# A change to a kernel

A Trainium2 kernel in raw Bass. Each change is traced through the code before it is run; then its result is given, and at the end why.

## The inputs

From the reference program:

~~~python
D_MODEL = 1024
BATCH = 1
SEQ = 512
DEPTH = 2
HEAD_DIM = 64
NSA_HEADS = 8
NSA_KV_GROUPS = 2
NSA_HPG = NSA_HEADS // NSA_KV_GROUPS
CMP_LEN = 32
CMP_STRIDE = 16
CMP_HIDDEN = 256
SEL_BLOCK = 64
SEL_TOPK = 16
WINDOW = 512
NSA_QBLOCK = 64
FORCE_BONUS = 1e4
GLA_HEADS = 4
GLA_DK = 32
GLA_DV = 64
GLA_RANK = 16
GLA_TAU = 16.0
GLA_CHUNK = 64
SG_GROUPS = 4
SG_CH = 64
SG_CHUNK = 128
NSA_W = NSA_HEADS * HEAD_DIM
GLA_W = GLA_HEADS * GLA_DV
SG_W = SG_GROUPS * SG_CH
D_MIX = NSA_W + GLA_W + SG_W
KV_W = NSA_KV_GROUPS * HEAD_DIM
IN_SIZES = (NSA_W, KV_W, KV_W, KV_W, KV_W, KV_W, KV_W, NSA_HEADS * 3,
            GLA_HEADS * GLA_DK, GLA_HEADS * GLA_DK, GLA_W, GLA_RANK, GLA_W, 2 * SG_W)
D_IN = sum(IN_SIZES)
D_FF = -(-8 * D_MODEL // (3 * 256)) * 256
ROPE_THETA = 10000.0
NORM_EPS = 1e-6
DEPTH_2 = 1
GRID_W = 64
CTX_LEN = 256
Q_BLOCK = 128
DIFF_HEADS = 4
DIFF_V_DIM = 2 * HEAD_DIM
DIFF_WIDTH = DIFF_HEADS * DIFF_V_DIM
GQA_Q_HEADS = 8
GQA_KV_HEADS = 2
def setup_inputs(seed=0):
    out = dict(first_inputs(seed))
    for name, value in second_inputs(seed + 1).items():
        if name != "x":
            out[name + "_2"] = value
    return out
def setup_inputs(seed=0):
    import zlib
    import numpy as np
    out = dict(_drawn_inputs(seed))
    spreads = {}
    factors = {'attn_norm': 4.719,
     'cmp_pos_k': 8.0,
     'cmp_pos_v': 3.573,
     'gla_b_up': 5.949,
     'gla_norm': 8.0,
     'sg_ln_g': 8.0,
     'sg_ln_b': 8.0,
     'ffn_norm': 4.953,
     'final_norm': 2.759,
     'b_mod_2': 6.382,
     'norm1_g_2': 8.0,
     'norm2_g_2': 8.0,
     'diff_lq1_2': 8.0,
     'diff_lk1_2': 8.0,
     'diff_lq2_2': 5.757,
     'diff_lk2_2': 3.771,
     'diff_subln_g_2': 8.0,
     'gqa_q_norm_g_2': 8.0,
     'gqa_k_norm_g_2': 8.0,
     'peer_wq_2': 3.835,
     'peer_subkeys_2': 3.808,
     'peer_u_2': 4.279,
     'peer_v_2': 3.805,
     'final_norm_g_2': 2.838}
    for name, (base, spread) in spreads.items():
        noise = np.random.default_rng([zlib.crc32(name.encode()), seed]).standard_normal(out[name].shape)
        drawn = base * np.exp(spread * noise) if base else spread * noise
        out[name] = __import__('jax').numpy.asarray(drawn.astype(out[name].dtype))
    for name, factor in factors.items():
        out[name] = (out[name] * factor).astype(out[name].dtype)
    return out
~~~

## The kernel

This version passes the check below. Parts that the changes do not touch are left out, as marked.

~~~python
import itertools
from contextlib import ExitStack
import numpy as np
import concourse.bass as bass
from concourse import mybir
F32 = mybir.dt.float32
F32R = mybir.dt.float32r
BF16 = mybir.dt.bfloat16
U32 = mybir.dt.uint32
ALU = mybir.AluOpType
ACT = mybir.ActivationFunctionType
AX_X = mybir.AxisListType.X
P = 128
D = 1024
KT = D // P
S = 512
ST = S // P
CTX = 256
HD = 64
DEPTH = 2
FF = 2816
FT = FF // P
NC_BLK = (S - 32) // 16 + 1
# ... lines 24 to 28 left out
Z_ROWS = 1280
T_VS, T_VW, T_GV, T_V, T_U, T_GR = 0, 128, 256, 512, 768, 1024
T_COLS = 1280
# ... lines 32 to 39 left out
def sbuf(nc, shape, dt):
    return nc.sbuf_tensor(f"sbuf{next(NAMES)}", shape, dt)
def psum(nc, shape, dt):
    return nc.psum_tensor(f"psum{next(NAMES)}", shape, dt)
class Sems:
    def __init__(self, nc, ctx):
        self.nc, self.ctx = nc, ctx
    def one(self, name, credit=0):
        handle = self.ctx.enter_context(self.nc.semaphore(f"{name}_{next(NAMES)}"))
        self.ctx.callback(self.nc.gpsimd.sem_clear, handle)
        if credit:
            self.nc.gpsimd.sem_inc(handle, credit)
        return handle
    def two(self, name, credit=0):
        return [self.one(name + "0", credit), self.one(name + "1", credit)]
# ... lines 55 to 64 left out
def split_products(nc, acc, kt, w_high, w_low, x_high, x_low, ready=None):
    for k in range(kt):
        if ready:
            ready(k)
        nc.tensor.matmul(acc, w_high(k), x_high(k), start=(k == 0), stop=False)
        nc.tensor.matmul(acc, w_high(k), x_low(k), start=False, stop=False)
        mm = nc.tensor.matmul(acc, w_low(k), x_high(k), start=False, stop=(k == kt - 1))
    return mm
# ... lines 73 to 81 left out
def load_all(nc, moves):
    with ExitStack() as ctx:
        landed = Sems(nc, ctx).one("copies_landed")
        block = ctx.enter_context(nc.Block())
        @block.sync
        def _(sp):
            for dst, src in moves:
                sp.dma_start(dst, src).then_inc(landed, 16)
            sp.wait_ge(landed, 16 * len(moves))
def rmsnorm(nc, C, src, gain, dst, n=S, shift=None, gain_src=None, high=None, low=None, then_load=None,
            src_landed=None, weights=None):
    with ExitStack() as ctx:
        sem = Sems(nc, ctx)
# ... lines 95 to 97 left out
        total = ctx.enter_context(psum(nc, [P, S], F32))
        squared, summed, rooted, inverted, scaled, done, highs, gain_landed = [
            sem.one(x) for x in ("squared", "summed", "rooted", "inverted", "scaled", "norm_done", "highs_made", "gain_landed")]
        block = ctx.enter_context(nc.Block())
        @block.sync
        def _(sp):
            if gain_src is not None:
                sp.dma_start(gain, gain_src).then_inc(gain_landed, 16)
            if then_load is not None:
                then_load(sp)
# ... lines 108 to 123 left out
        def _(pe):
            for k in range(KT):
                pe.wait_ge(squared, k + 1)
                mm = nc.tensor.matmul(total[:, :n], C.ones[:, :], squares[:, k, :n], start=(k == 0), stop=(k == KT - 1))
            mm.then_inc(summed, 1)
# ... lines 129 to 152 left out
def turn_and_project(nc, C, weight, src, x, gate=None):
    with ExitStack() as ctx:
        sem = Sems(nc, ctx)
        w = ctx.enter_context(sbuf(nc, [P, 2, D], F32))
        w_high, w_low = [ctx.enter_context(sbuf(nc, [P, 2, D], F32R)) for _ in range(2)]
        x_high, x_low = [ctx.enter_context(sbuf(nc, [P, KT, S], F32R)) for _ in range(2)]
        ps = ctx.enter_context(psum(nc, [P, 4, S], F32))
        acc = ctx.enter_context(psum(nc, [P, 2, S], F32))
        w_landed = sem.two("w_landed")
        turned, highs, lows, high_done, low_done, mm_done, added = [sem.one(x) for x in (
            "turned", "highs_made", "lows_made", "high_done", "low_done", "mm_done", "added")]
        block = ctx.enter_context(nc.Block())
        @block.sync
        def _(sp):
            for m in range(KT):
                if m >= 2:
                    sp.wait_ge(low_done, m - 1)
                sp.dma_start(w[:, m % 2, :], weight[m]).then_inc(w_landed[m % 2], 16)
# ... lines 171 to 220 left out
    blocks = 6 * D // S // DEPTH
# ... lines 222 to 225 left out
        sem = Sems(nc, ctx)
        w_high, w_low = [ctx.enter_context(sbuf(nc, [P, 2, FT * P], F32R)) for _ in range(2)]
        sums = ctx.enter_context(sbuf(nc, [P, 2, 2, S], F32))
        acc = ctx.enter_context(psum(nc, [P, 2, S], F32))
        total = ctx.enter_context(psum(nc, [P, S], F32))
        high_done, low_done, mm_done, added = [sem.one(x) for x in ("high_done", "low_done", "mm_done", "added")]
        part = lambda h: slice(h * FT * P // 2, (h + 1) * FT * P // 2)
        mod_landed, mixed, summed = sem.two("mod_landed"), sem.one("mixed"), sem.one("mod_summed")
        block = ctx.enter_context(nc.Block())
# ... lines 235 to 274 left out
        def _(act):
            for m in range(KT):
                act.wait_ge(w_landed, 16 * (m + 1))
                if m >= 2:
                    act.wait_ge(mm_done, m - 1)
                for h in range(2):
                    nc.scalar.activation(w_high[:, m % 2, part(h)], w[:, part(h)], ACT.Copy).then_inc(high_done, 1)
# ... lines 282 to 315 left out
    def __init__(self, nc, ctx, weight):
        assert FT % 2 == 0
        self.nc, self.weight = nc, weight
        sem = Sems(nc, ctx)
        self.w = ctx.enter_context(sbuf(nc, [P, 2, KT * P], F32))
        self.w_high, self.w_low = [ctx.enter_context(sbuf(nc, [P, 2, KT * P], F32R)) for _ in range(2)]
        self.w_landed, self.high_done = sem.two("w_landed"), sem.two("high_done")
        self.low_done, self.mm_done = sem.two("low_done", 1), sem.two("mm_done", 1)
    def load(self, sp):
        for j in range(2):
            sp.dma_start(self.w[:, j, :], self.weight[j, 0]).then_inc(self.w_landed[j], 16)
# ... lines 327 to 341 left out
        nc, w, w_high, w_low = self.nc, self.w, self.w_high, self.w_low
        w_landed, low_done, mm_done = self.w_landed, self.low_done, self.mm_done
# ... lines 344 to 358 left out
            def _(sp):
                def body(p, s):
                    for j in range(2):
                        sp.wait_ge(low_done[j], 2 * p + s + 2)
                        sp.dma_start(w[:, j, :], self.weight[j, 2 * p + s + 1]).then_inc(w_landed[j], 16)
                paired(sp, FT - 1, body)
                load_next(sp)
            @block.tensor
            def _(pe):
                def body(p, s):
                    pe.wait_ge(product[s], p + 1)
                    for j in range(2):
                        pe.wait_ge(low_done[j], 2 * p + s + 2)
                        split_products(nc, acc[:, 2 * s + j, :], KT, lambda k: w_high[:, j, k * P:(k + 1) * P],
                                       lambda k: w_low[:, j, k * P:(k + 1) * P], lambda k: h_high[:, k, :],
                                       lambda k: h_low[:, k, :]).then_inc(mm_done[j], 1)
                paired(pe, FT, body)
            @block.scalar
            def _(act):
                def gate(p, s, split_next):
                    split_next(0)
                    act.wait_ge(product[s], p + 1)
                    act.wait_ge(mm_done[0], 2 * p + s + 2)
                    nc.scalar.activation(sig[:, s, :], acc[:, 2 * s, :], ACT.Silu).then_inc(gated[s], 1)
                    split_next(1)
                ahead(act, self.high, gate)
# ... lines 385 to 400 left out
class Item:
    def __init__(self, q, k, v, kind, keys, first_q=False, first_k=False, first_v=False):
# ... lines 403 to 414 left out
    def blocks(self, t):
# ... lines 416 to 418 left out
class Rows:
    def __init__(self, tiles, high, low, n):
        self.tiles, self.high, self.low, self.n = tiles, high, low, n
        self.results, self.used = len(tiles), len(tiles) * KT * P
    def loads(self, w):
        return [(w[:, m * KT * P:(m + 1) * KT * P], tile[0]) for m, tile in enumerate(self.tiles)]
    def finish(self, m):
        return self.tiles[m][1]
class Cols:
    def __init__(self, weight, width, dst, high, low, n):
        self.weight, self.width, self.dst, self.high, self.low, self.n = weight, width, dst, high, low, n
        self.each = min(S // width, n // P)
        self.results, self.used = n // P // self.each, KT * width
# ... lines 432 to 435 left out
class Projection:
    Z = 4
    def __init__(self, nc, ctx, C, units, tables=(None, None, None), tables_landed=None, tables_need=0):
        self.nc, self.C, self.units = nc, C, units
        self.cos, self.sin, self.rot = tables
        self.tables_landed, self.tables_need = tables_landed, tables_need
        self.w = ctx.enter_context(sbuf(nc, [P, 2, max(x.used for x in units)], F32))
        self.w_landed = Sems(nc, ctx).two("w_landed")
        self.need, loaded = [], [0, 0]
        for u, unit in enumerate(units):
            loaded[u % 2] += len(unit.loads(self.w[:, u % 2, :]))
            self.need.append(16 * loaded[u % 2])
# ... lines 448 to 454 stand in the diff
        R = len(results)
        res0 = running([unit.results for unit in units])
        how = [units[u].finish(m) for u, m in results]
        norms, ropes = running(["norm" in x for x in how]), running(["rope" in x for x in how])
        first = lambda r: results[r][1] == 0
        with ExitStack() as ctx:
            sem = Sems(nc, ctx)
            sb = lambda shape, dt=F32: ctx.enter_context(sbuf(nc, shape, dt))
            w_high, w_low = [sb(list(w.shape), F32R) for _ in range(2)]
# ... lines 464 to 466 left out
            acc = ctx.enter_context(psum(nc, [P, 4, S], F32))
            total = ctx.enter_context(psum(nc, [P, 2, S], F32))
            turned = ctx.enter_context(psum(nc, [P, 2, S], F32))
            (high_done, low_done, mm_done, evacuated, squared, summed, rooted, inverted, normed, turn_done, cos_done, sin_done,
             roped) = [sem.one(x) for x in ("high_done", "low_done", "mm_done", "evacuated", "squared", "summed", "rooted",
                                            "inverted", "normed", "turn_done", "cos_done", "sin_done", "roped")]
            stored = [sem.one(f"stored{i}") for i in range(Z)]
            block = ctx.enter_context(nc.Block())
            def place(r):
# ... lines 476 to 479 left out
                rows = slice(m * unit.each * P, (m + 1) * unit.each * P)
# ... lines 481 to 486 left out
            def _(sp):
                def store(r):
# ... lines 489 to 492 left out
                    else:
                        sp.wait_ge(roped, ropes[r] + 1)
                    buffer, dst = place(r)
                    sp.dma_start(dst, buffer).then_inc(stored[r % Z], 16)
                for r in range(R):
                    u = results[r][0]
# ... lines 499 to 510 stand in the diff
            def _(pe):
                def products(r):
                    u, m = results[r]
                    unit, s = units[u], u % 2
# ... lines 515 to 541 left out
                def turn(r):
# ... lines 543 to 550 left out
                        pe.wait_ge(sin_done, i - 1)
                    nc.tensor.matmul(turned[:, i % 2, 0:n], self.rot[:, :], z[:, r % Z, 0:n],
                                     start=True, stop=True).then_inc(turn_done, 1)
# ... lines 554 to 559 stand in the diff
                        turn(r - 2)
            @block.scalar
            def _(act):
                def split(u):
                    used = units[u].used
                    act.wait_ge(self.w_landed[u % 2], self.need[u])
                    if u >= 2:
                        act.wait_ge(mm_done, res0[u - 1])
                    nc.scalar.activation(w_high[:, u % 2, 0:used], w[:, u % 2, 0:used], ACT.Copy).then_inc(high_done, 1)
                def evacuate(r):
                    n, i = width(r), norms[r]
                    act.wait_ge(mm_done, r + 1)
                    if "norm" in how[r]:
                        if i >= 2:
                            act.wait_ge(summed, i - 1)
                        nc.scalar.activation(sq[:, i % 2, 0:n], acc[:, r % 4, 0:n], ACT.Square).then_inc(squared, 1)
                    if r >= Z:
                        act.wait_ge(stored[r % Z], 16 * (r // Z))
                    nc.scalar.activation(z[:, r % Z, 0:n], acc[:, r % 4, 0:n], ACT.Copy).then_inc(evacuated, 1)
                def take_root(r):
# ... lines 580 to 583 left out
                    nc.scalar.activation(root[:, i % 2, 0:n], total[:, i % 2, 0:n], ACT.Sqrt, bias=C.eps[:, 0:1],
                                         scale=1.0 / HD).then_inc(rooted, 1)
                split(0)
                for r in range(R + 1):
                    if r < R:
# ... lines 589 to 594 stand in the diff
            def _(dve):
                def lower(u):
                    used = units[u].used
                    dve.wait_ge(high_done, u + 1)
                    nc.vector.tensor_tensor(w_low[:, u % 2, 0:used], w[:, u % 2, 0:used], w_high[:, u % 2, 0:used].bitcast(F32),
                                            ALU.subtract).then_inc(low_done, 1)
# ... lines 601 to 611 left out
                def rotate(r):
# ... lines 613 to 620 left out
                    dve.wait_ge(turn_done, i + 1)
                    nc.vector.tensor_tensor(t2[:, i % 2, 0:n], turned[:, i % 2, 0:n], self.sin[:, 0:n],
                                            ALU.mult).then_inc(sin_done, 1)
                    dve.wait_ge(cos_done, i + 1)
                    dve.wait_ge(sin_done, i + 1)
                    nc.vector.tensor_tensor(z[:, r % Z, 0:n], t1[:, i % 2, 0:n], t2[:, i % 2, 0:n], ALU.add).then_inc(roped, 1)
                lower(0)
# ... lines 628 to 633 stand in the diff
                        rotate(r - 2)
def warm_up(nc, C, bank):
    for _ in range(WARM):
        nc.tensor.matmul(bank[:, :], C.ident_r[:, :], C.ident_r[:, :].unsqueeze(1).to_broadcast([P, S // P, P]),
                         start=True, stop=True)
def attention(nc, C, items, q_src, k_src, v_src, n_q, n_k, n_v, keypad, dv, out, gates=None, own_mask=None, lam=None,
# ... lines 640 to 646 left out
    RING, LEAD = 3 if side else 4, 2
# ... lines 648 to 655 left out
    with ExitStack() as ctx:
        sem = Sems(nc, ctx)
        sb = lambda shape, dt=F32: ctx.enter_context(sbuf(nc, shape, dt))
# ... lines 659 to 685 left out
        block = ctx.enter_context(nc.Block())
# ... lines 687 to 691 left out
        def _(sp):
            for i in range(N):
# ... lines 694 to 703 left out
                        sp.wait_ge(q_lowered, n - RING + 1)
                    for half in range(2):
                        sp.dma_start(q_in[half * HD:(half + 1) * HD, r, :], q_src(x.q)).then_inc(q_landed[r], 16)
# ... lines 707 to 712 stand in the diff
        def _(pe):
            def raw(i, n):
                x = items[i]
# ... lines 716 to 1018 left out
        def _(pool):
# ... lines 1020 to 1031 left out
            def add(i, u):
# ... lines 1033 to 1037 left out
                nc.gpsimd.tensor_tensor(place, part[:, n % 2, :, :], place, ALU.add).then_inc(added, 1)
            for i in range(min(LEAD + 1, N)):
                lower(i)
            for i in range(N):
                if i + LEAD + 1 < N:
                    lower(i + LEAD + 1)
                if side:
                    for step in range(block0[i], block0[i + 1]):
                        side.pool(pool, step)
                    if i >= LEAD and adds_to(i - LEAD):
                        add(i - LEAD, 0)
                elif adds_to(i):
                    for u in range(HALVES):
                        add(i, u)
# ... lines 1052 to 1200 stand in the diff
        self.nc, self.C, self.A, self.l = nc, C, A, l
        self.zT, self.ztok, self.rank_d, self.out = zT, ztok, rank_d, out
        sem = Sems(nc, ctx)
        sb = lambda shape: ctx.enter_context(sbuf(nc, shape, F32))
# ... lines 1205 to 1218 left out
        self.bank = ctx.enter_context(psum(nc, [P, S], F32))
# ... lines 1220 to 1228 left out
        self.base = [3] + [8 + 6 * n for n in range(8)] + [55]
# ... lines 1230 to 1241 left out
    def load(self, sp):
        A, l, zT, ztok = self.A, self.l, self.zT, self.ztok
        tokens = lambda at, n: ztok[:, at:at + n].rearrange("(t p) c -> p t c", p=P)
        for dst, src in ((self.rank[:, :], self.rank_d), (self.wup[:, :], A["gla_up"][l]), (self.bup[:, :], A["gla_b"][l]),
                         (self.q[:, :], zT[Z_GQ:Z_GQ + P, :]), (self.k[:, :], zT[Z_GK:Z_GK + P, :])):
            sp.dma_start(dst, src).then_inc(self.up_landed, 16)
        for dst, src in ((self.vu, tokens(T_V, 512)), (self.w, A["sg_w"][l]), (self.sbias[:, :], A["sg_b"][l]),
                         (self.lng, A["sg_lng"][l].to_broadcast([P, 256])), (self.lnb, A["sg_lnb"][l].to_broadcast([P, 256])),
                         (self.causal[:, :], A["c_causal"])):
            sp.dma_start(dst, src).then_inc(self.sg_landed, 16)
        for dst, src in ((self.v[:, :, :], tokens(T_GV, 256)), (self.r[:, :, :], tokens(T_GR, 256)),
                         (self.mask[:, :, :], A["c_levels"]), (self.norm[:, :], A["gla_g"][l].to_broadcast([P, HD]))):
# ... lines 1254 to 1257 left out
        nc, H, DK, bank = self.nc, self.H, self.DK, self.bank
# ... lines 1259 to 1296 left out
        nc, C = self.nc, self.C
# ... lines 1298 to 1330 left out
        nc, bank, S_OUT = self.nc, self.bank, slice(768, 1024)
# ... lines 1332 to 1478 left out
        sem = Sems(nc, ctx)
        sb = lambda shape: ctx.enter_context(sbuf(nc, shape, F32))
        b = sb([P, 6 * KT])
        n1s, n2s, l, prod, tot, e = sb([P, KT]), sb([P, KT]), sb([P, 4, HD]), sb([P, 2, HD]), sb([P, 2]), sb([P, 2])
        landed, biased, done, exped = [sem.one(x) for x in ("landed", "biased", "dve_done", "exp_done")]
        block = ctx.enter_context(nc.Block())
        @block.sync
        def _(sp):
            sp.dma_start(b[:, :], bias).then_inc(landed, 16)
            sp.dma_start(n1s[:, :], n1).then_inc(landed, 16)
            sp.dma_start(n2s[:, :], n2).then_inc(landed, 16)
            for i in range(4):
                sp.dma_start(l[:, i, :], lqk[i].to_broadcast([P, HD])).then_inc(landed, 16)
# ... lines 1492 to 1508 left out
        def _(act):
            act.wait_ge(done, 5)
            nc.scalar.activation(e[:, :], tot[:, :], ACT.Exp).then_inc(exped, 1)
def turn(nc, C, count, src, take):
    with ExitStack() as ctx:
        sem = Sems(nc, ctx)
        ps = ctx.enter_context(psum(nc, [P, 4, S], F32))
        turned, taken = sem.one("turned"), sem.one("taken")
        block = ctx.enter_context(nc.Block())
        @block.tensor
        def _(pe):
            for i in range(count):
                if i >= 4:
                    pe.wait_ge(taken, i - 3)
                nc.tensor.transpose(ps[:, i % 4, 0:P], src(i), C.ident[:, :]).then_inc(turned, 1)
        @block.vector
        def _(dve):
            for i in range(count):
                dve.wait_ge(turned, i + 1)
                take(dve, i, ps[:, i % 4, 0:P]).then_inc(taken, 1)
class QueryPicks:
    T, Z, NEAR, KEPT = TOPK, 4, 4, 112
    def __init__(self, nc, ctx, C, A, high, low):
        self.nc, self.C, self.A, self.high, self.low = nc, C, A, high, low
        self.w = ctx.enter_context(sbuf(nc, [P, 2, 2 * KT * P], F32))
        self.w_landed = Sems(nc, ctx).two("w_landed")
    def load(self, sp, h):
        for m in range(2):
            sp.dma_start(self.w[:, h % 2, m * KT * P:(m + 1) * KT * P], self.A["wq"][2 * h + m]
                         ).then_inc(self.w_landed[h % 2], 16)
    def run(self, stream, ids, weights, iota, iota_landed):
        nc, C, A, w, T, Z, KEPT = self.nc, self.C, self.A, self.w, self.T, self.Z, self.KEPT
# ... lines 1541 to 1562 left out
            def _(sp):
                for h in range(PH):
                    if h >= 2:
                        sp.wait_ge(scored, h - 1)
                    for p in range(2):
                        sp.dma_start(kk[:, h % 2, p, :], A["keys"][2 * h + p]).then_inc(keys_landed[h % 2], 16)
                    if h + 2 < PH:
                        sp.wait_ge(low_done, h + 1)
                        self.load(sp, h + 2)
# ... lines 1572 to 1739 left out
RING = 8
# ... lines 1741 to 1743 left out
def peer_experts(nc, C, xT, hT, h_tok, stream, ids, weights, ut, u, v, u_in, y, x_d):
    DENSE = (ST - GT) * P
# ... lines 1746 to 1752 left out
    rows = [(xT, hT)[r // 4][:, r % 4 * 2:r % 4 * 2 + 2, :].rearrange("p k s -> p (k s)") for r in range(RING)]
# ... lines 1754 to 1764 left out
        sem = Sems(nc, ctx)
        sb = lambda shape, dt=F32: ctx.enter_context(sbuf(nc, shape, dt))
        odd = sb([P, D])
        u_high, u_low = sb([P, 2, D], F32R), sb([P, 2, D], F32R)
        h_high, h_low = sb([P, KT, DENSE], F32R), sb([P, KT, DENSE], F32R)
# ... lines 1770 to 1783 left out
        turned, copied, high_made, low_made, one_made, equal_made, parts_made, gates_begun, gates_made, gates_taken, a_made, gelu_done, w_made, y_made = [sem.one(x) for x in (
            "picks_turned", "picks_copied", "high_made", "low_made", "one_made", "equal_made", "parts_made", "gates_begun", "gates_made", "gates_taken", "a_made", "gelu_done", "w_made", "y_made")]
# ... lines 1786 to 1789 left out
        block = ctx.enter_context(nc.Block())
# ... lines 1791 to 2047 left out
    xT=(D, S), gains1=(DEPTH, P, KT), gains2=(DEPTH, P, KT), gain_end=(P, KT),
    w_fm=(DEPTH, Z_ROWS // P, P, D), w_tm=(DEPTH, D, T_COLS), w_small=(DEPTH, P, KT, 40),
    cw1=(DEPTH, 2, P, 16, 256), cw2=(DEPTH, 2, P, 2, HD), cpos=(DEPTH, 2, P, 16),
# ... lines 2051 to 2061 left out
def build(nc, A, out, stop=None):
    with ExitStack() as ctx:
        sb = lambda shape, dt=F32: ctx.enter_context(sbuf(nc, shape, dt))
        dram = lambda name, shape: nc.dram_tensor(name, shape, F32).ap()
# ... lines 2066 to 2071 left out
        with ExitStack() as c2:
            sem = Sems(nc, c2)
            landed, made, cond_landed = sem.one("consts_landed"), sem.one("consts_made"), sem.one("cond_landed")
# ... lines 2075 to 2078 left out
            def _(sp):
                for dst, name in ((C.ident, "c_ident"), (C.ones64, "c_ones64"), (mask_q, "c_mask_q"),
                                  (mask_k, "c_mask_k")):
                    sp.dma_start(dst[:, :], A[name]).then_inc(landed, 16)
                sp.dma_start(cond[:, :, :], A["cvec"]).then_inc(cond_landed, 16)
            @block.scalar
            def _(act):
                act.wait_ge(cond_landed, 16)
                nc.scalar.activation(C.cond[:, :, :], cond[:, :, :], ACT.Silu)
            @block.vector
            def _(dve):
# ... lines 2090 to 2092 left out
                nc.vector.tensor_copy(C.ident_b[:, :], C.ident[:, :]).then_inc(made, 1)
                nc.vector.tensor_copy(C.ident_r[:, :], C.ident[:, :]).then_inc(made, 1)
                nc.vector.tensor_copy(C.mask_q[:, :], mask_q[:, :]).then_inc(made, 1)
                nc.vector.tensor_copy(C.mask_k[:, :], mask_k[:, :]).then_inc(made, 1)
                nc.vector.tensor_scalar(C.neg_ident[:, :], C.ident[:, :], -1.0, None, ALU.mult).then_inc(made, 1)
        xT, hT, mod = sb([P, KT, S]), sb([P, KT, S]), sb([P, 6 * KT, 2])
# ... lines 2099 to 2103 left out
def store_x(nc, xT, hT, out, stop):
    moves = [(out[k * P:(k + 1) * P, :], (xT if stop == "b1" else hT)[:, k, :]) for k in range(KT)]
    load_all(nc, moves)
def block1(nc, A, C, xT, hT, mod, keep):
    dram = lambda name, shape: nc.dram_tensor(name, shape, F32).ap()
    zT, ztok = dram("zT", (Z_ROWS, S)), dram("ztok", (S, T_COLS))
# ... lines 2110 to 2120 stand in the diff
                gain, cos, sin, rot = sb([P, KT]), sb([P, S]), sb([P, S]), sb([P, P])
                h_high, h_low = sb([P, KT, S], F32R), sb([P, KT, S], F32R)
                tables_landed = Sems(nc, c2).one("tables_landed")
                ends = [("rope", roped[at:at + P, :]) for at in (0, 128, 256, 384)]
                ends += [("plain", zT[Z_KC:Z_KC + P, :]), ("plain", zT[Z_VC:Z_VC + P, :])]
# ... lines 2126 to 2152 stand in the diff
            def k_src(k):
                b, g = k // 2, k % 2
                return roped[krow[b] + g * HD:krow[b] + (g + 1) * HD, :] if b else kc_d[g]
# ... lines 2156 to 2159 left out
            attention(nc, C, items, lambda h: roped[h * HD:(h + 1) * HD, :], k_src, v_src, 8, 6, 6, S, HD, heads,
                      gates=gates, own_mask=(cmp_q, cmp_k), side=side)
            c2.close()
            turn_and_project(nc, C, A["w_out"][l], heads, xT)
        with ExitStack() as ctx:
            a_high, a_low = [ctx.enter_context(sbuf(nc, [P, FT, S], F32R)) for _ in range(2)]
            w_down, down_landed = ctx.enter_context(sbuf(nc, [P, FT * P], F32)), Sems(nc, ctx).one("w_down_landed")
            with ExitStack() as c2:
                gain, h_high, h_low = [c2.enter_context(sbuf(nc, *x)) for x in (([P, KT], F32), ([P, KT, S], F32R),
# ... lines 2169 to 2180 left out
def block2(nc, A, C, xT, hT, mod):
    dram = lambda name, shape: nc.dram_tensor(name, shape, F32).ap()
# ... lines 2183 to 2185 left out
    with ExitStack() as ctx:
# ... lines 2187 to 2190 left out
        with ExitStack() as c2:
            sb2 = lambda shape, dt=F32: c2.enter_context(sbuf(nc, shape, dt))
            cos, sin, rot, gqg, gkg = sb2([P, S]), sb2([P, S]), sb2([P, P]), sb2([P, 1]), sb2([P, 1])
            h_high, h_low = sb2([P, KT, S], F32R), sb2([P, KT, S], F32R)
# ... lines 2195 to 2368 left out
~~~

## The check

Each version is built for the chip and then run in the instruction-level simulator with its race detector on. The run must end, and the outputs must be finite and agree with the reference within bounds. A version can fail by a data race, a semaphore race, a deadlock, NaN or inf, wrong values, a read of memory that it has not written, or a refusal by the build. The simulator fills memory that was never written with NaN and refuses most reads of bytes that still belong to an earlier tile. The race detector takes semaphore waits and drains, with what follows from them, as order. Queue order serves between TensorE's matmuls and transposes, except in the row-tile case below; on another engine it does not order a compute instruction's write after an earlier compute instruction's read, whatever the distance. It also counts as data races, when nothing orders them, two engines on one PSUM bank and 32-partition quadrant, reads included; two matmuls from different row tiles of one tiling mode into one bank and quadrant; and two Pool instructions in which different Q7 cores both read or both write the same 16 partitions, the cores being counted from each operand's start partition. A wait on an engine's compute instruction covers its earlier compute instructions. Most reads of SBUF or PSUM bytes last written under another tensor's name are refused, padding included.

## Change 1, to the kernel above

~~~diff
--- before.py
+++ after.py
@@ -448,7 +448,7 @@
     def load(self, sp, u):
         for dst, src in self.units[u].loads(self.w[:, u % 2, :]):
             sp.dma_start(dst, src).then_inc(self.w_landed[u % 2], 16)
-    def run(self, load_next=None):
+    def run(self, front=None):
         nc, C, units, w, Z = self.nc, self.C, self.units, self.w, self.Z
         U = len(units)
         results = [(u, m) for u, unit in enumerate(units) for m in range(unit.results)]
@@ -499,12 +499,14 @@
                     if first(r) and u + 2 < U:
                         sp.wait_ge(low_done, u + 1)
                         self.load(sp, u + 2)
-                    if load_next is not None and r == R // 2:
-                        load_next(sp)
                     if r >= 3:
                         store(r - 3)
+                    if front is not None:
+                        front.sync(sp, r, stored)
                 for r in range(max(0, R - 3), R):
                     store(r)
+                if front is not None:
+                    front.last_sync(sp)
                 for s in range(min(Z, R)):
                     sp.wait_ge(stored[s], 16 * ((R - 1 - s) // Z + 1))
             @block.tensor
@@ -554,6 +556,8 @@
                 for r in range(R + 2):
                     if r < R:
                         products(r)
+                    if front is not None:
+                        front.tensor(pe, r, total, self.rot)
                     if 1 <= r < R + 1 and "norm" in how[r - 1]:
                         head_sums(r - 1)
                     if r >= 2 and "rope" in how[r - 2]:
@@ -589,6 +593,8 @@
                         if first(r) and results[r][0] + 1 < U:
                             split(results[r][0] + 1)
                         evacuate(r)
+                    if front is not None:
+                        front.scalar(act, r, total)
                     if r >= 1 and "norm" in how[r - 1]:
                         take_root(r - 1)
             @block.vector
@@ -628,6 +634,8 @@
                 for r in range(R + 2):
                     if r < R and first(r) and results[r][0] + 1 < U:
                         lower(results[r][0] + 1)
+                    if front is not None:
+                        front.vector(dve, r, total)
                     if 1 <= r < R + 1 and "norm" in how[r - 1]:
                         normalise(r - 1)
                     if r >= 2 and "rope" in how[r - 2]:
@@ -707,6 +715,8 @@
                 if x.first_v:
                     at = v[0:x.keys, x.v, 0, 0:dv] if x.keys < P else v[:, x.v, 0:x.kt, 0:dv]
                     sp.dma_start(at, v_src(x.v)).then_inc(v_landed[x.v], 16)
+                if i == LEAD and side:
+                    side.load(sp)
                 if i == 0 and wide:
                     sp.dma_start(gain[:, :], subln.to_broadcast([P, P])).then_inc(gain_landed, 16)
         @block.tensor
@@ -1052,149 +1062,175 @@
             if side:
                 for i in range(N - LEAD, N):
                     add(i, 0)
-def cast_masks(nc, src_q, src_k, cmp_q, cmp_k):
+def load_and_cast(nc, moves, src_q, src_k, cmp_q, cmp_k):
     with ExitStack() as ctx:
         sem = Sems(nc, ctx)
         q, k = ctx.enter_context(sbuf(nc, [P, ST, 32], F32)), ctx.enter_context(sbuf(nc, [32, S], F32))
-        landed, cast = sem.one("landed"), sem.one("cast")
+        landed, moved, cast = sem.one("landed"), sem.one("moved"), sem.one("cast")
         block = ctx.enter_context(nc.Block())
         @block.sync
         def _(sp):
             sp.dma_start(q[:, :, :], src_q).then_inc(landed, 16)
             sp.dma_start(k[:, :], src_k).then_inc(landed, 16)
+            for dst, src in moves:
+                sp.dma_start(dst, src).then_inc(moved, 16)
+            sp.wait_ge(moved, 16 * len(moves))
         @block.vector
         def _(dve):
             dve.wait_ge(landed, 32)
             nc.vector.tensor_copy(cmp_q[:, :, :], q[:, :, :]).then_inc(cast, 1)
             nc.vector.tensor_copy(cmp_k[:, :], k[:, :]).then_inc(cast, 1)
-def gates_and_rank(nc, C, weight, h, gates, rank_d):
-    with ExitStack() as ctx:
+class FrontWork:
+    def __init__(self, nc, ctx, C, A, l, zT, w1_first, gates, rank_d, kc_d, vc_d, h_high, h_low):
+        self.nc, self.C, self.A, self.l, self.zT, self.gates, self.rank_d = nc, C, A, l, zT, gates, rank_d
+        self.kc_d, self.vc_d, self.h_high, self.h_low = kc_d, vc_d, h_high, h_low
+        nb = NC_BLK
         sem = Sems(nc, ctx)
-        w = ctx.enter_context(sbuf(nc, [P, KT, 40], F32))
-        g, r = [ctx.enter_context(sbuf(nc, [40, S], F32)) for _ in range(2)]
-        acc = ctx.enter_context(psum(nc, [P, S], F32))
-        turned = ctx.enter_context(psum(nc, [P, ST, 24], F32))
-        landed, mm_done, made, turn_done, stored = [
-            sem.one(x) for x in ("w_landed", "mm_done", "made", "turn_done", "stored")]
-        block = ctx.enter_context(nc.Block())
-        @block.sync
-        def _(sp):
-            sp.dma_start(w[:, :, :], weight).then_inc(landed, 16)
-            sp.wait_ge(made, 2)
-            sp.dma_start(rank_d, r[24:40, :]).then_inc(stored, 16)
-            sp.wait_ge(stored, 16)
-        @block.tensor
-        def _(pe):
-            pe.wait_ge(landed, 16)
-            for k in range(KT):
-                mm = nc.tensor.matmul(acc[0:40, :], w[:, k, :], h[:, k, :], start=(k == 0), stop=(k == KT - 1))
-            mm.then_inc(mm_done, 1)
-            pe.wait_ge(made, 1)
-            for t in range(ST):
-                mm = nc.tensor.transpose(turned[:, t, :], g[0:24, t * P:(t + 1) * P], C.ident[0:24, 0:24])
-            mm.then_inc(turn_done, 1)
-        @block.scalar
-        def _(act):
-            act.wait_ge(mm_done, 1)
-            nc.scalar.activation(g[:, :], acc[0:40, :], ACT.Sigmoid).then_inc(made, 1)
-            nc.scalar.activation(r[:, :], acc[0:40, :], ACT.Copy).then_inc(made, 1)
-            act.wait_ge(turn_done, 1)
-            nc.scalar.activation(gates[:, :, :], turned[:, :, :], ACT.Copy)
-def compress(nc, C, A, l, zT, w1s, w1_landed, kc_d, vc_d, load_next):
-    nb = NC_BLK
-    with ExitStack() as ctx:
-        sem = Sems(nc, ctx)
-        sb = lambda shape: ctx.enter_context(sbuf(nc, shape, F32))
-        raw, w2s, poss = sb([P, 4, S]), sb([P, 2, 2, HD]), sb([P, 2, 16])
-        blocks, hidt = sb([P, 2, 16, 2 * nb]), sb([2 * nb, 2, 256])
-        hid = sb([P, 4, 2 * nb])
-        rot, kc_cos, kc_sin = sb([P, P]), sb([HD, 2 * nb]), sb([HD, 2 * nb])
-        kc, kcos, ksin, kout, vc = sb([HD, 2 * nb]), sb([HD, 2 * nb]), sb([HD, 2 * nb]), sb([HD, 2 * nb + 1]), sb([nb, 2, HD])
-        acc = ctx.enter_context(psum(nc, [P, 2, S], F32))
-        acct = ctx.enter_context(psum(nc, [P, S], F32))
-        acck = ctx.enter_context(psum(nc, [P, 2, S], F32))
-        landed, hid_mm, blocks_made, hidt_made, hid_turned, hid_made, kc_mm, kc_copied, turned, vc_mm, dve_done, roped, vc_made, stored = [
-            sem.one(x) for x in ("landed", "hid_mm", "blocks_made", "hidt_made", "hid_turned", "hid_made", "kc_mm", "kc_copied", "turned",
-                                 "vc_mm", "parts_made", "roped", "vc_made", "stored")]
-        block = ctx.enter_context(nc.Block())
-        @block.sync
-        def _(sp):
-            n = 0
+        sb = lambda shape, dt=F32: ctx.enter_context(sbuf(nc, shape, dt))
+        self.w, self.w_high, self.w_low = sb([P, KT, 40]), sb([P, KT, 40], F32R), sb([P, KT, 40], F32R)
+        self.g, self.r = sb([40, S]), sb([40, S])
+        self.w1s = (w1_first, sb([P, 16, 256]))
+        self.raw, self.w2s, self.poss = sb([P, 4, S]), sb([P, 2, 2, HD]), sb([P, 2, 16])
+        self.blocks, self.hidt, self.hid = sb([P, 2, 16, 2 * nb]), sb([2 * nb, 2, 256]), sb([P, 4, 2 * nb])
+        self.kc_cos, self.kc_sin = sb([HD, 2 * nb]), sb([HD, 2 * nb])
+        self.kc, self.kcos, self.ksin = sb([HD, 2 * nb]), sb([HD, 2 * nb]), sb([HD, 2 * nb])
+        self.kout, self.vc = sb([HD, 2 * nb + 1]), sb([nb, 2, HD])
+        (self.small_landed, self.w1_landed, self.raw_landed, self.small_high, self.small_low, self.gates_mm, self.made,
+         self.gates_turned, self.gates_taken, self.hid_mm, self.blocks_made, self.hidt_made, self.hid_turned, self.hid_made,
+         self.kc_mm, self.kc_copied, self.turned, self.vc_mm, self.parts_made, self.roped, self.vc_made, self.stored) = [
+            sem.one(x) for x in (
+                "small_landed", "w1_landed", "raw_landed", "small_high", "small_low", "gates_mm", "made", "gates_turned",
+                "gates_taken", "hid_mm", "blocks_made", "hidt_made", "hid_turned", "hid_made", "kc_mm", "kc_copied", "turned",
+                "vc_mm", "parts_made", "roped", "vc_made", "stored")]
+    def load(self, sp):
+        A, l = self.A, self.l
+        sp.dma_start(self.w[:, :, :], A["w_small"][l]).then_inc(self.small_landed, 16)
+        for j in range(2):
+            sp.dma_start(self.w2s[:, j, :, :], A["cw2"][l][j]).then_inc(self.w1_landed, 16)
+            sp.dma_start(self.poss[:, j, :], A["cpos"][l][j]).then_inc(self.w1_landed, 16)
+            sp.dma_start(self.w1s[j] if j == 0 else self.w1s[1][:, :, :], A["cw1"][l, j]).then_inc(self.w1_landed, 16)
+        for dst, src in ((self.kc_cos, "c_kcos"), (self.kc_sin, "c_ksin")):
+            sp.dma_start(dst[:, :], A[src]).then_inc(self.w1_landed, 16)
+    def sync(self, sp, r, stored):
+        if r == 7:
             for j in range(2):
+                sp.wait_ge(stored[j], 16)
                 base = (Z_KC, Z_VC)[j]
                 for g in range(2):
-                    rows = zT[base + g * HD:base + (g + 1) * HD, :]
-                    sp.dma_start(raw[0:HD, 2 * j + g, :], rows).then_inc(landed, 16)
-                    sp.dma_start(raw[HD:P, 2 * j + g, 0:S - 1], rows[:, 1:S]).then_inc(landed, 16)
-                sp.dma_start(w2s[:, j, :, :], A["cw2"][l][j]).then_inc(landed, 16)
-                sp.dma_start(poss[:, j, :], A["cpos"][l][j]).then_inc(landed, 16)
-            for dst, src in ((rot, "c_rot"), (kc_cos, "c_kcos"), (kc_sin, "c_ksin")):
-                sp.dma_start(dst[:, :], A[src]).then_inc(landed, 16)
-            load_next(sp)
-            sp.wait_ge(roped, 2)
-            for g in range(2):
-                sp.dma_start(kc_d[g], kout[:, g * nb:(g + 1) * nb + 1]).then_inc(stored, 16)
-            sp.wait_ge(vc_made, 1)
-            for g in range(2):
-                sp.dma_start(vc_d[g], vc[:, g, :]).then_inc(stored, 16)
-            sp.wait_ge(stored, 64)
-        @block.tensor
-        def _(pe):
+                    rows = self.zT[base + g * HD:base + (g + 1) * HD, :]
+                    sp.dma_start(self.raw[0:HD, 2 * j + g, :], rows).then_inc(self.raw_landed, 16)
+                    sp.dma_start(self.raw[HD:P, 2 * j + g, 0:S - 1], rows[:, 1:S]).then_inc(self.raw_landed, 16)
+            sp.wait_ge(self.made, 2)
+            sp.dma_start(self.rank_d, self.r[24:40, :]).then_inc(self.stored, 16)
+    def last_sync(self, sp):
+        nb = NC_BLK
+        sp.wait_ge(self.vc_made, 1)
+        for g in range(2):
+            sp.dma_start(self.vc_d[g], self.vc[:, g, :]).then_inc(self.stored, 16)
+        sp.wait_ge(self.roped, 2)
+        for g in range(2):
+            sp.dma_start(self.kc_d[g], self.kout[:, g * nb:(g + 1) * nb + 1]).then_inc(self.stored, 16)
+        sp.wait_ge(self.stored, 80)
+    def tensor(self, pe, r, banks, rot):
+        nc, C, nb = self.nc, self.C, NC_BLK
+        if r == 2:
+            pe.wait_ge(self.small_low, 1)
+            split_products(nc, banks[0:40, 0, :], KT, lambda k: self.w_high[:, k, :], lambda k: self.w_low[:, k, :],
+                           lambda k: self.h_high[:, k, :], lambda k: self.h_low[:, k, :]).then_inc(self.gates_mm, 1)
+        if r == 5:
+            pe.wait_ge(self.made, 2)
+            for t in range(ST):
+                mm = nc.tensor.transpose(banks[:, 1, t * 24:(t + 1) * 24], self.g[0:24, t * P:(t + 1) * P],
+                                         C.ident[0:24, 0:24])
+            mm.then_inc(self.gates_turned, 1)
+        if r in (12, 13):
+            j = r - 12
+            if j == 0:
+                pe.wait_ge(self.w1_landed, 16 * 8)
+            pe.wait_ge(self.blocks_made, 16 * (j + 1))
+            for ch in range(16):
+                w1 = self.w1s[j][:, ch, :]
+                mm = nc.tensor.matmul(banks[0:2 * nb, 0, j * 256:(j + 1) * 256], self.blocks[:, j, ch, :], w1,
+                                      start=(ch == 0), stop=(ch == 15))
+            mm.then_inc(self.hid_mm, 1)
+        if r == 15:
+            pe.wait_ge(self.hidt_made, 2)
+            pe.wait_ge(self.gates_taken, 1)
             for j in range(2):
-                pe.wait_ge(w1_landed[j], 16)
-                pe.wait_ge(blocks_made, 16 * (j + 1))
-                for ch in range(16):
-                    mm = nc.tensor.matmul(acc[0:2 * nb, j, 0:256], blocks[:, j, ch, :], w1s[j][:, ch, :],
-                                          start=(ch == 0), stop=(ch == 15))
-                mm.then_inc(hid_mm, 1)
-            for j in range(2):
-                pe.wait_ge(hidt_made, j + 1)
                 for m in range(2):
                     at = (2 * j + m) * 2 * nb
-                    mm = nc.tensor.transpose(acct[:, at:at + 2 * nb], hidt[:, j, m * P:(m + 1) * P],
+                    mm = nc.tensor.transpose(banks[:, 1, at:at + 2 * nb], self.hidt[:, j, m * P:(m + 1) * P],
                                              C.ident[0:2 * nb, 0:2 * nb])
-            mm.then_inc(hid_turned, 1)
-            pe.wait_ge(hid_made, 1)
+            mm.then_inc(self.hid_turned, 1)
+        if r == 17:
+            pe.wait_ge(self.hid_made, 1)
             for m in range(2):
-                mm = nc.tensor.matmul(acck[0:HD, 0, 0:2 * nb], w2s[:, 0, m, :], hid[:, m, :], start=(m == 0), stop=(m == 1))
-            mm.then_inc(kc_mm, 1)
+                mm = nc.tensor.matmul(banks[0:HD, 1, 256:256 + 2 * nb], self.w2s[:, 0, m, :], self.hid[:, m, :],
+                                      start=(m == 0), stop=(m == 1))
+            mm.then_inc(self.kc_mm, 1)
             for g in range(2):
                 for m in range(2):
-                    mm = nc.tensor.matmul(acck[0:nb, 1, g * HD:(g + 1) * HD], hid[:, 2 + m, g * nb:(g + 1) * nb],
-                                          w2s[:, 1, m, :], start=(m == 0), stop=(m == 1))
-            mm.then_inc(vc_mm, 1)
-            pe.wait_ge(kc_copied, 1)
-            nc.tensor.matmul(acck[0:HD, 0, 128:128 + 2 * nb], rot[0:HD, 0:HD], kc[:, :], start=True,
-                             stop=True).then_inc(turned, 1)
-        @block.scalar
-        def _(act):
-            for j in range(2):
-                act.wait_ge(hid_mm, j + 1)
-                nc.scalar.activation(hidt[:, j, :], acc[0:2 * nb, j, 0:256], ACT.Gelu_apprx_tanh).then_inc(hidt_made, 1)
-            act.wait_ge(hid_turned, 1)
-            nc.scalar.activation(hid[:, :, :], acct[:, 0:8 * nb].rearrange("p (i n) -> p i n", i=4),
-                                 ACT.Copy).then_inc(hid_made, 1)
-            act.wait_ge(kc_mm, 1)
-            nc.scalar.activation(kc[:, :], acck[0:HD, 0, 0:2 * nb], ACT.Copy).then_inc(kc_copied, 1)
-            act.wait_ge(vc_mm, 1)
-            nc.scalar.activation(vc[:, :, :], acck[0:nb, 1, 0:2 * HD].rearrange("p (g d) -> p g d", g=2),
-                                 ACT.Copy).then_inc(vc_made, 1)
-        @block.vector
-        def _(dve):
-            nc.vector.memset(kout[:, 2 * nb:2 * nb + 1], 0.0).then_inc(roped, 1)
-            dve.wait_ge(landed, 16 * 15)
-            for j in range(2):
-                for ch in range(16):
-                    nc.vector.tensor_scalar(blocks[:, j, ch, :].rearrange("p (g n) -> p g n", g=2),
-                                            raw[:, 2 * j:2 * j + 2, 2 * ch:2 * ch + 16 * (nb - 1) + 1:16],
-                                            poss[:, j, ch:ch + 1], None, ALU.add).then_inc(blocks_made, 1)
-            dve.wait_ge(kc_copied, 1)
-            nc.vector.tensor_tensor(kcos[:, :], kc[:, :], kc_cos[:, :], ALU.mult).then_inc(dve_done, 1)
-            dve.wait_ge(turned, 1)
-            nc.vector.tensor_tensor(ksin[:, :], acck[0:HD, 0, 128:128 + 2 * nb], kc_sin[:, :],
-                                    ALU.mult).then_inc(dve_done, 1)
-            dve.wait_ge(dve_done, 2)
-            nc.vector.tensor_tensor(kout[:, 0:2 * nb], kcos[:, :], ksin[:, :], ALU.add).then_inc(roped, 1)
+                    mm = nc.tensor.matmul(banks[0:nb, 1, 384 + g * HD:384 + (g + 1) * HD],
+                                          self.hid[:, 2 + m, g * nb:(g + 1) * nb], self.w2s[:, 1, m, :],
+                                          start=(m == 0), stop=(m == 1))
+            mm.then_inc(self.vc_mm, 1)
+        if r == 19:
+            pe.wait_ge(self.kc_copied, 1)
+            nc.tensor.matmul(banks[0:HD, 1, 320:320 + 2 * nb], rot[0:HD, 0:HD], self.kc[:, :], start=True,
+                             stop=True).then_inc(self.turned, 1)
+    def scalar(self, act, r, banks):
+        nc, nb = self.nc, NC_BLK
+        if r == 0:
+            act.wait_ge(self.small_landed, 16)
+            nc.scalar.activation(self.w_high[:, :, :], self.w[:, :, :], ACT.Copy).then_inc(self.small_high, 1)
+        if r == 3:
+            act.wait_ge(self.gates_mm, 1)
+            nc.scalar.activation(self.g[:, :], banks[0:40, 0, :], ACT.Sigmoid).then_inc(self.made, 1)
+            nc.scalar.activation(self.r[:, :], banks[0:40, 0, :], ACT.Copy).then_inc(self.made, 1)
+        if r == 6:
+            act.wait_ge(self.gates_turned, 1)
+            nc.scalar.activation(self.gates[:, :, :], banks[:, 1, 0:96].rearrange("p (t c) -> p t c", t=ST),
+                                 ACT.Copy).then_inc(self.gates_taken, 1)
+        if r in (13, 14):
+            j = r - 13
+            act.wait_ge(self.hid_mm, j + 1)
+            nc.scalar.activation(self.hidt[:, j, :], banks[0:2 * nb, 0, j * 256:(j + 1) * 256],
+                                 ACT.Gelu_apprx_tanh).then_inc(self.hidt_made, 1)
+        if r == 16:
+            act.wait_ge(self.hid_turned, 1)
+            nc.scalar.activation(self.hid[:, :, :], banks[:, 1, 0:8 * nb].rearrange("p (i n) -> p i n", i=4),
+                                 ACT.Copy).then_inc(self.hid_made, 1)
+        if r == 18:
+            act.wait_ge(self.kc_mm, 1)
+            nc.scalar.activation(self.kc[:, :], banks[0:HD, 1, 256:256 + 2 * nb], ACT.Copy).then_inc(self.kc_copied, 1)
+            act.wait_ge(self.vc_mm, 1)
+            nc.scalar.activation(self.vc[:, :, :], banks[0:nb, 1, 384:512].rearrange("p (g d) -> p g d", g=2),
+                                 ACT.Copy).then_inc(self.vc_made, 1)
+    def vector(self, dve, r, banks):
+        nc, nb = self.nc, NC_BLK
+        if r == 0:
+            nc.vector.memset(self.kout[:, 2 * nb:2 * nb + 1], 0.0).then_inc(self.roped, 1)
+        if r == 1:
+            dve.wait_ge(self.small_high, 1)
+            nc.vector.tensor_tensor(self.w_low[:, :, :], self.w[:, :, :], self.w_high[:, :, :].bitcast(F32),
+                                    ALU.subtract).then_inc(self.small_low, 1)
+        if r in (9, 10, 11, 12):
+            if r == 9:
+                dve.wait_ge(self.raw_landed, 16 * 8)
+                dve.wait_ge(self.w1_landed, 16 * 8)
+            j = (r - 9) // 2
+            for ch in range((r - 9) % 2 * 8, (r - 9) % 2 * 8 + 8):
+                nc.vector.tensor_scalar(self.blocks[:, j, ch, :].rearrange("p (g n) -> p g n", g=2),
+                                        self.raw[:, 2 * j:2 * j + 2, 2 * ch:2 * ch + 16 * (nb - 1) + 1:16],
+                                        self.poss[:, j, ch:ch + 1], None, ALU.add).then_inc(self.blocks_made, 1)
+        if r == 19:
+            dve.wait_ge(self.kc_copied, 1)
+            nc.vector.tensor_tensor(self.kcos[:, :], self.kc[:, :], self.kc_cos[:, :], ALU.mult).then_inc(self.parts_made, 1)
+            dve.wait_ge(self.turned, 1)
+            nc.vector.tensor_tensor(self.ksin[:, :], banks[0:HD, 1, 320:320 + 2 * nb], self.kc_sin[:, :],
+                                    ALU.mult).then_inc(self.parts_made, 1)
+            dve.wait_ge(self.parts_made, 2)
+            nc.vector.tensor_tensor(self.kout[:, 0:2 * nb], self.kcos[:, :], self.ksin[:, :], ALU.add).then_inc(self.roped, 1)
 class SideBranches:
     H, DK, LEVELS = 4, 32, [1] + GLA_LEVELS
     def __init__(self, nc, ctx, C, A, l, zT, ztok, rank_d, scratch, out):
@@ -2110,11 +2146,13 @@
     roped = dram("roped", (768, S))
     rank_d = dram("rank", (16, S))
     kc_d, vc_d = dram("kc", (2, HD, NC_BLK + 1)), dram("vc", (2, NC_BLK, HD))
-    load_all(nc, [(xT[:, k, :], A["xT"][k * P:(k + 1) * P, :]) for k in range(KT)])
     gates = keep.enter_context(sbuf(nc, [P, ST, 24], F32))
+    cmp_q, cmp_k = [keep.enter_context(sbuf(nc, x, BF16)) for x in ([P, ST, 32], [32, S])]
+    load_and_cast(nc, [(xT[:, k, :], A["xT"][k * P:(k + 1) * P, :]) for k in range(KT)], A["c_cmp_q"], A["c_cmp_k"],
+                  cmp_q, cmp_k)
     with nc.Fori(0, DEPTH) as l:
         with ExitStack() as ctx:
-            heads, w1_landed = ctx.enter_context(sbuf(nc, [P, ST, D], F32)), Sems(nc, ctx).two("w1_landed")
+            heads = ctx.enter_context(sbuf(nc, [P, ST, D], F32))
             w1_first = heads[:, :, :].rearrange("p t (a c) -> p (t a) c", c=256)
             with ExitStack() as c2:
                 sb = lambda shape, dt=F32: c2.enter_context(sbuf(nc, shape, dt))
@@ -2126,27 +2164,21 @@
                 ends += [("rope", roped[at:at + P, :]) for at in (512, 640)]
                 ends += [("plain", zT[Z_GQ:Z_GQ + P, :]), ("plain", zT[Z_GK:Z_GK + P, :])]
                 made = [(A["w_fm"][l][i], how, None, dst) for i, (how, dst) in enumerate(ends)]
-                units = [Rows(made[i:i + 2], h_high, h_low, S) for i in range(0, 10, 2)]
+                units = [Rows(made[i:i + 2], h_high, h_low, S) for i in (4, 0, 2, 6, 8)]
                 units += [Cols(A["w_tm"][l][:, c:c + 256], 256, ztok[:, c:c + 256], h_high, h_low, S)
                           for c in range(0, T_COLS, 256)]
                 projection = Projection(nc, c2, C, units, (cos, sin, rot), tables_landed, 48)
+                front = FrontWork(nc, c2, C, A, l, zT, w1_first, gates, rank_d, kc_d, vc_d, h_high, h_low)
                 def load_ahead(sp):
                     projection.load(sp, 0)
                     projection.load(sp, 1)
                     for dst, src in ((cos, "c_cos"), (sin, "c_sin"), (rot, "c_rot")):
                         sp.dma_start(dst[:, :], A[src]).then_inc(tables_landed, 16)
+                    front.load(sp)
                 rmsnorm(nc, C, xT, gain[:, :], hT, gain_src=A["gains1"][l], high=h_high, low=h_low, then_load=load_ahead)
-                projection.run(lambda sp: sp.dma_start(w1_first, A["cw1"][l, 0]).then_inc(w1_landed[0], 16))
-            gates_and_rank(nc, C, A["w_small"][l], hT, gates, rank_d)
+                projection.run(front)
             c2 = ctx.enter_context(ExitStack())
             side = SideBranches(nc, c2, C, A, l, zT, ztok, rank_d, hT, heads)
-            with ExitStack() as c3:
-                w1_second = c3.enter_context(sbuf(nc, [P, 16, 256], F32))
-                nc.sync.dma_start(w1_second[:, :, :], A["cw1"][l, 1]).then_inc(w1_landed[1], 16)
-                compress(nc, C, A, l, zT, (w1_first, w1_second), w1_landed, kc_d, vc_d, side.load)
-            sb = lambda shape, dt=F32: c2.enter_context(sbuf(nc, shape, dt))
-            cmp_q, cmp_k = sb([P, ST, 32], BF16), sb([32, S], BF16)
-            cast_masks(nc, A["c_cmp_q"], A["c_cmp_k"], cmp_q, cmp_k)
             items = [Item(h, 2 * b + h // 4, 2 * b + h // 4, kind, keys, b == 0, h % 4 == 0, h % 4 == 0)
                      for b, kind, keys in ((0, "small", NC_BLK), (1, "causal", S), (2, "causal", S)) for h in range(8)]
             krow, vcol = (None, 512, 640), (None, T_VS, T_VW)
~~~

### Trace

1. Hunks in order.
- `run(front)` replaces `load_next`; hooks `front.sync`, `last_sync`, `tensor`, `scalar`, `vector` enter the projection loops and receive PSUM `total` [P,2,S].
- `attention`: `side.load(sp)` is issued at `i == LEAD`.
- `load_and_cast`: loads xT under `moved`, casts masks once.
- `gates_and_rank` and `compress` become `FrontWork`: banks are `total[:,0]` and `total[:,1]`; `w1_landed` is one semaphore; gates use split products.
- `block1`: `cmp_q`, `cmp_k` move to `keep`; unit order (4,0,2,6,8); `front.load` joins `load_ahead`.

2. Result count. Five Rows give 10 results. Cols: each = min(512//256, 4) = 2, results = 4//2 = 2, five units give 10. R = 20. PE and DVE run r = 0..21, ACT r = 0..20, so hooks up to 19 all fire. No printed end is "norm", so `total` has no other user in block1 unless the left-out lines use it.

3. Sync at r == 7. Results 0 and 1 are now KC and VC (`made[4:6]`), stored under `stored[0]`, `stored[1]`. By r = 7 SP has issued store(0..4). store(4) also increments `stored[0]`. Can `wait_ge(stored[0], 16)` be met by mixed increments? store(4) follows evacuate(4), which holds `act.wait_ge(stored[0], 16 * (4 // 4))`. store(4) is a rope result and waits `roped`, which follows evacuation of z slot 0 (that wait is left out, but the rotate needs z). So store(0) was at 16 before store(4) began. store(5) is issued at r = 8, after the wait on `stored[1]`. The raw reads of zT follow both stores.

4. DMA counts. `raw_landed`: 2×2×2 = 8, wait 128. `w1_landed`: 3×2+2 = 8, wait 128, full count on both PE and DVE. `stored`: rank 1 + vc 2 + kc 2 = 5, wait 80. All are full totals.

5. Raw reads. Highest column is 30 + 16·30 = 510 for ch = 15, nb = 31; the upper half is written over 0:511. In range and written.

6. Bank 0. PE r=2 writes `banks[0:40,0,:]`; ACT r=3 reads it twice, `made` reaches 2; PE r=5 waits `made >= 2`, so the r=12 write follows those reads. PE r=12 writes `banks[0:62,0,0:256]` and increments `hid_mm` to 1. PE r=13 writes `banks[0:62,0,256:512]`, the same bank and quadrants 0 and 1. ACT at r=13 waits `hid_mm >= 1` only and reads `banks[0:62,0,0:256]`. In the removed code the two groups sat in `acc[:,0]` and `acc[:,1]`, separate banks. The Trainium skill, page "PSUM — Partial Sum Buffer", states that two engines on one bank and quadrant collide even at disjoint columns.

7. Is either order forced indirectly? ACT r=13 runs evacuate(13) first, which waits `mm_done >= 14`, i.e. products(13). On PE the front hook at r=13 comes after products(13), so that wait covers products(13) and hook 12, not hook 13. The Gelu is therefore not ordered after the j=1 matmuls. The other way: PE hook 13 waits `blocks_made >= 32` from DVE's hook at r=12. DVE before that waits on `high_done` for lower at r ≤ 12; first(12) holds (Cols results start at 10, 12, 14), lower of unit 7 waits split(7), which ACT issues at r=12, before the r=13 Gelu. products(13) waits on ACT evacuations at most around result 9 (four acc slots), earlier than the Gelu. PE cannot wait on anything after the Gelu before products(13) without deadlock, since the Gelu follows evacuate(13), which needs products(13); between products(13) and hook 13 stands only the `blocks_made` wait. So the Gelu read of bank 0 and 16 matmuls into bank 0 are unordered, and both start right after products(13) completes. This is a PSUM bank conflict on every schedule as the detector reads order.

8. Bank 1, early. PE r=5 transposes into 0:96, ACT r=6 reads after `gates_turned`; PE r=15 waits `gates_taken` and `hidt_made >= 2` before writing 0:248. ACT r=16 reads after `hid_turned`; PE r=17 waits `hid_made`. Ordered.

9. Bank 1, late. PE r=17 writes kc at 256:318, then vc at 384:512. ACT r=18 reads kc after `kc_mm`, but evacuate(18) first waits products(18), which follows all of hook 17 on PE, so the vc matmuls are covered. PE r=19 writes 320:382 after `kc_copied`; the ACT vc copy comes after the kc copy and is not covered by `kc_copied`. products(19) waits on evacuations of earlier results only; evacuate(19) follows but PE cannot wait on it before. So the rot matmul and the vc read share bank 1, quadrant 0, unordered: a second conflict. DVE's `ksin` read after `turned` is likewise unordered with that ACT read.

10. Accumulation flags. The r=13 `start` clears bits over bank 0 but not data, and group 0 is finished; the sequential groups in bank 1 behave alike. Values would be intact.

11. Deadlock? DVE r=9 waits `raw_landed`, issued by SP at r=7 after store(4) (needs rotate(4) at DVE r=6) and `low_done`; SP waits `made >= 2` from ACT r=3. PE r=2 waits `small_low` from DVE r=1, which needs ACT r=0 hook after evacuate(0). PE r=12 waits DVE r=10. All point backward; no cycle.

12. Space. FrontWork adds per partition: raw 8 KiB, second w1 16 KiB, blocks 2·16·62·4 = 7936 B, g and r 4 KiB, hidt 2 KiB, hid 1 KiB, small pieces about 6 KiB; about 45 KiB. Live beside it: xT, hT 32 KiB, heads 16, h_high/low 32, cos/sin 4.5, projection w, w_high, w_low 16 each = 48, z 8 and the left-out t1 and t2 buffers. The printed parts give roughly 186 KiB; the rest is not printed, so the total cannot be formed against about 208 KiB usable. A refusal is possible, not shown.

13. Operands. The f32r matmul with 40 columns into `banks[0:40,0,:]` uses the same dtypes as other split products. `rot[0:HD,0:HD]` is the F32 table, loaded under `tables_landed`; turn(2) at PE r=4 presumably waits it in left-out lines. `side.load` in attention reads `rank_d`, stored before `wait_ge(self.stored, 80)` closed the projection block; when side steps begin relative to the load is left out, and they wait on their landed semaphores. `cmp_q`, `cmp_k` are written before the loop under the same names.

14. Weighing. The bank 0 conflict of step 7 between the Gelu at ACT r=13 and the j=1 matmuls at PE r=13 is unordered on every schedule and comes first; the bank 1 conflict of step 9 follows. A space refusal is possible but not established. The forecast is a data race.

Verdict before the run: it fails with a data race (chance of passing: 6 in 100).

### Result

The version failed with a data race.

~~~text
PsumBankConflict: PSUM bank conflict (core 0): Activation READ(psum96) and the earlier PE WRITE(psum96) both use PSUM bank 4, partitions 0-31, and nothing orders them: the earlier instruction is PE instruction #500 and engine Activation is only synchronized with PE instructions through #490.
Prior Instruction I-962 :  PE Matmult out=[dt.float32@psum96_set+256:[[1024, 62], [1, 256]]] in=[dt.float32@sbuf43_set+2304:[[4096, 128], [1, 256]], dt.float32@sbuf47_set+1550:[[1984, 128], [1, 62]]] start_tensor_calc=False stop_tensor_calc=False tile_size=(128, 64) tile_position=(0, 0) 
Current Instruction I-1351 : ACT Activation wait:S[hid_mm_66]>=1 out=[dt.float32@sbuf48_set:[[512, 62], [1, 256]]] in=[dt.float32@psum96_set:[[1024, 62], [1, 256]], 0, 1, 0] func=ActivationFunctionType.Gelu_apprx_tanh  update:S[hidt_made_68]++1
~~~

## Trying a fix

Step 7 found this fault: PSUM bank 4 is bank 0 of `total` (psum96). The Gelu waits only for `hid_mm` at 1 and is ordered through PE #490, while the second group's matmul is PE #500. Step 9 names the same slip in bank 1.

~~~diff
--- before.py
+++ after.py
@@ -1177,4 +1177,5 @@
         if r == 19:
             pe.wait_ge(self.kc_copied, 1)
+            pe.wait_ge(self.vc_made, 1)
             nc.tensor.matmul(banks[0:HD, 1, 320:320 + 2 * nb], rot[0:HD, 0:HD], self.kc[:, :], start=True,
                              stop=True).then_inc(self.turned, 1)
@@ -1194,5 +1195,5 @@
         if r in (13, 14):
             j = r - 13
-            act.wait_ge(self.hid_mm, j + 1)
+            act.wait_ge(self.hid_mm, 2)
             nc.scalar.activation(self.hidt[:, j, :], banks[0:2 * nb, 0, j * 256:(j + 1) * 256],
                                  ACT.Gelu_apprx_tanh).then_inc(self.hidt_made, 1)
~~~

Both Gelu reads now follow both hidden groups, and the rotation matmul follows the last Activation read of bank 1, so `turned` orders the `ksin` read too. PE hook 13 needs only `blocks_made` from DVE r = 12, and `vc_made` needs PE hook 17, so no cycle arises. The build already fitted. The remaining risk is a later fault, likely around the moved `side.load`, hidden by the first stop. Chance of passing: 85 in 100.

The patched version passed the check.

The pass confirms that both waits build, deadlock nowhere and leave no conflict; it was not run on a chip. The patch cures the conflict. It gives up the overlap of the first Gelu with the j = 1 matmuls, and of the rotation matmul with the `vc` copy. No run tested the `vc_made` wait alone. No further place needs mending: the `kc` read at r = 18 is covered by the `mm_done` wait of `evacuate(18)`.

## Why change 1 failed

The rule is stated in the Trainium skill, "PSUM — Partial Sum Buffer": two engines on one bank and quadrant collide even at disjoint columns. A chip would be harmed where the two overlap, with status 1004 and mostly wrong reads. The removed `compress` was protected by `acc[0:2 * nb, j, 0:256]`, one bank per j, so a wait for `j + 1` groups was enough there.

The trace in hindsight. Steps 6 and 7 decided it, by the right cause and the right pair.

Step 1 says that all five hooks receive `total`. Only `front.tensor`, `front.scalar` and `front.vector` do: `front.sync` is handed `stored`, and `front.last_sync` takes `sp` alone and is called after SP's store loops.

Step 12's "small pieces about 6 KiB" is low. The sum is 3840 + 1024 + 128 + 1240 + 252 + 512 = 6996 bytes, so FrontWork adds 46644 bytes per partition. The version was built and simulated, which settles the space doubt.

Step 9's conflict was never reported by a run, since the first stop came before it. The patched version orders that pair before any run could show it.

Several steps rested on left-out lines: step 2 on other users of `total`, step 3 on the wait inside `rotate`, step 7 on the waits of `products`, step 12 on the size of `z`, step 13 on the `rot` wait. The patched version leaves all of these lines as they were, and it passes.

To carry over. When separate PSUM accumulators are folded into column ranges of a borrowed PSUM tensor, list for each bank every TensorE write and every ScalarE or VectorE read or write. Check that each pair from two different engines that shares a 32-partition quadrant of that bank is ordered, by a wait or by what follows from one, since disjoint columns in one bank and quadrant do not separate them.
